# A change to a kernel

A Trainium2 kernel in Tile. Each change is traced through the code before it is run; then its result is given, and at the end why.

## The inputs

From the reference program:

~~~python
D_MODEL = 1024
BATCH = 1
SEQ = 2048
DEPTH = 1
GRID_W = 64
CTX_LEN = 256
D_MIX = D_MODEL
RET_HEADS = 4
RET_DK = 128
RET_DV = 128
RET_W = RET_HEADS * RET_DV
RET_CHUNK = 128
ATT_HEADS = 8
ATT_KV_HEADS = 2
ATT_DH = 64
ATT_W = ATT_HEADS * ATT_DH
ATT_BLOCK = 128
WINDOW = 128
ROPE_BASE = 10000.0
EPS = 1e-6
NEG = -1e30
SPLIT_SIZES = (RET_HEADS * RET_DK, RET_HEADS * RET_DK, RET_W, RET_W,
               ATT_W, ATT_KV_HEADS * ATT_DH, ATT_KV_HEADS * ATT_DH, ATT_W)
IN_COLS = 4 * RET_W + 2 * ATT_W + 2 * ATT_KV_HEADS * ATT_DH
kernel_name = "hymba_retention_swa_sink_prefix_dit"
_drawn_inputs = setup_inputs
def setup_inputs(seed: int = 0) -> dict:
    key = jax.random.key(seed)
    ks = jax.random.split(key, 12)
    f32 = jnp.float32
    x = jax.random.normal(ks[0], (BATCH, SEQ, D_MODEL), f32)
    c = jax.random.normal(ks[1], (BATCH, D_MODEL), f32)
    ctx = jax.random.normal(ks[2], (BATCH, CTX_LEN, D_MODEL), f32)
    c_ctx = jax.random.normal(ks[3], (D_MODEL,), f32)
    w_ada = jax.random.normal(ks[4], (DEPTH, D_MODEL, 3 * D_MODEL), f32) * (0.5 * D_MODEL ** -0.5)
    b_ada = jax.random.normal(ks[5], (DEPTH, 3 * D_MODEL), f32) * 0.02
    w_in = jax.random.normal(ks[6], (DEPTH, D_MODEL, IN_COLS), f32) * (D_MODEL ** -0.5)
    base_logit = jnp.log(2.0 ** (5.0 + jnp.arange(RET_HEADS, dtype=f32)) - 1.0)
    ret_decay_logit = base_logit[None, None, :] + 0.1 * jax.random.normal(ks[7], (DEPTH, 2, RET_HEADS), f32)
    ret_gn_w = 1.0 + 0.02 * jax.random.normal(ks[8], (DEPTH, RET_W), f32)
    att_sink = 0.5 * jax.random.normal(ks[9], (DEPTH, ATT_HEADS), f32)
    w_out = jax.random.normal(ks[10], (DEPTH, D_MIX, D_MODEL), f32) * (D_MIX ** -0.5)
    final_norm_w = 1.0 + 0.02 * jax.random.normal(ks[11], (D_MODEL,), f32)
    return {"x": x, "c": c, "ctx": ctx, "c_ctx": c_ctx, "w_ada": w_ada, "b_ada": b_ada,
            "w_in": w_in, "ret_decay_logit": ret_decay_logit, "ret_gn_w": ret_gn_w,
            "att_sink": att_sink, "w_out": w_out, "final_norm_w": final_norm_w}
def setup_inputs(seed=0):
    import zlib
    import numpy as np
    out = dict(_drawn_inputs(seed))
    spreads = {}
    factors = {'ctx': 3.282, 'b_ada': 3.832, 'ret_gn_w': 8.0, 'att_sink': 8.0, 'final_norm_w': 2.826}
    for name, (base, spread) in spreads.items():
        noise = np.random.default_rng([zlib.crc32(name.encode()), seed]).standard_normal(out[name].shape)
        drawn = base * np.exp(spread * noise) if base else spread * noise
        out[name] = __import__('jax').numpy.asarray(drawn.astype(out[name].dtype))
    for name, factor in factors.items():
        out[name] = (out[name] * factor).astype(out[name].dtype)
    return out
~~~

## The kernel

This version passes the check below. Parts that the changes do not touch are left out, as marked.

~~~python
from contextlib import ExitStack
import concourse.bass as bass
import concourse.tile as tile
from concourse import mybir
from concourse.masks import make_identity
from concourse._compat import with_exitstack
F32 = mybir.dt.float32
F32R = mybir.dt.float32r
BF16 = mybir.dt.bfloat16
AF = mybir.ActivationFunctionType
ALU = mybir.AluOpType
PSUM = bass.MemoryType.PSUM
DRAM = bass.MemoryType.DRAM
P = 128
D = 1024
NK = D // P
SEQ = 2048
NB = SEQ // P
CTX = 256
GT = 512
RH = 4
AH = 8
EPS = 1e-6
NEG = -1e30
CHUNKS = ["rk0", "rv0", "rk1", "rv1", "rq0", "rq1", "kv", "aq0", "aq1", "rg0", "rg1", "ag0", "ag1"]
@with_exitstack
def tile_hymba(
    ctx: ExitStack,
    tc: tile.TileContext,
    xt: bass.AP,
    xn: bass.AP,
    ctxt: bass.AP,
    crow: bass.AP,
    wss: bass.AP,
    wgt: bass.AP,
    win: bass.AP,
    wout: bass.AP,
    par: bass.AP,
    fnw: bass.AP,
    roper: bass.AP,
    ropea: bass.AP,
    tabs: bass.AP,
    out: bass.AP,
):
    nc = tc.nc
    act, dve, pool, pe = nc.scalar, nc.vector, nc.gpsimd, nc.tensor
    const = ctx.enter_context(tc.tile_pool(name="const", bufs=1))
    dram = ctx.enter_context(tc.tile_pool(name="scratch", bufs=1, space=DRAM))
    d_qkv = dram.tile([NB, P, 3, RH, P], F32, name="d_qkv")
    d_aq = dram.tile([NB, P, AH, P], F32, name="d_aq")
    d_k = dram.tile([2, 2, 64, SEQ + CTX], F32, name="d_k")
    d_v = dram.tile([NB + 2, P, 2, P], F32, name="d_v")
    d_g = dram.tile([NB, P, 2, RH, P], F32, name="d_g")
    d_st = dram.tile([NB, P, 2, RH, P], F32, name="d_st")
    ident = const.tile([P, P], F32, name="ident")
    make_identity(nc, ident)
    ones = const.tile([P, P], F32, name="ones")
    dve.memset(ones, 1.0)
    pr = const.tile([P, 54], F32, name="pr")
    nc.sync.dma_start(pr, par)
    nbada = const.tile([P, 24], F32, name="nbada")
    dve.tensor_copy(nbada, pr[:, 24:48])
    lg = const.tile([P, 8], F32, name="lg")
    wdec = const.tile([P, 16], F32, name="wdec")
    wctx = const.tile([P, 16], F32, name="wctx")
    gC = const.tile([P, 8], F32, name="gC")
    nsink = const.tile([P, 8], F32, name="nsink")
    EPSV = (EPS, EPS * P)
    epst = const.tile([P, 2, 1], F32, name="epst")
    for i in range(2):
        dve.memset(epst[:, i], EPSV[i])
    hp = ctx.enter_context(tc.tile_pool(name="hp", bufs=2))
    def big(name, shape):
        if name in ("h2", "h0"):
            return hx.tile(shape, F32R, tag="big", name=name)
        return hp.tile(shape, F32R, tag="big", name=name)
    def rounded(dst, src, eng="pool"):
        if eng == "pool":
            pool.tensor_scalar(dst, src, 1.0, 0.0, op0=ALU.mult, op1=ALU.add)
        elif eng == "act":
            act.activation(dst, src, AF.Copy)
        else:
            dve.tensor_copy(dst, src)
    def inv_sqrt(tiles, src, scale, eps, shape):
        y, a = tiles
        act.activation(a, src, AF.Ln, bias=epst[:, eps], scale=scale)
        act.activation(y, a, AF.Exp, scale=-0.5)
        dve.scalar_tensor_tensor(a, src, EPSV[eps] / scale, y, op0=ALU.add, op1=ALU.mult)
        dve.scalar_tensor_tensor(a, a, -0.5 * scale, y, op0=ALU.mult, op1=ALU.mult)
        dve.scalar_tensor_tensor(y, a, 1.5, y, op0=ALU.add, op1=ALU.mult)
        return y
    p1 = ExitStack()
    ld = p1.enter_context(tc.tile_pool(name="ld", bufs=7))
    tp = p1.enter_context(tc.tile_pool(name="tp", bufs=8))
    wp = p1.enter_context(tc.tile_pool(name="wp", bufs=2))
    hx = p1.enter_context(tc.tile_pool(name="hx", bufs=1))
    pacc = p1.enter_context(tc.tile_pool(name="pacc", bufs=5, space=PSUM))
    ptp = p1.enter_context(tc.tile_pool(name="ptp", bufs=3, space=PSUM))
    def tmp(name, shape=(P, GT), dt=F32):
        return tp.tile(list(shape), dt, tag="t", name=name)
    sh = const.tile([P, NK, 2], F32, name="sh")
    sc = const.tile([P, NK, 2], F32, name="sc")
    acc2 = const.tile([P, NK, 2, 2], F32, name="acc2")
    def lnexp():
        tc.keep_in_program_order(act.preload_act_table_set("natural_log_exp_and_others"))
    def load_x(src, n, name):
        tiles = []
        per = min(NK, 1024 // n)
        for i in range(NK // per):
            t = ld.tile([P, per, n], F32, tag="ld", name=f"{name}_{i}")
            nc.sync.dma_start(t, src[:, i * per : (i + 1) * per, :])
            tiles.append(t)
        return [tiles[k // per][:, k % per, :] for k in range(NK)]
    def stats(xk, n, name):
        acc = None
        for k in range(NK):
            sq = tmp(f"sq_{name}_{k}")[:, :n]
            act.activation(sq, xk[k], AF.Square)
            if acc is not None:
                dve.tensor_tensor(sq, sq, acc, op=ALU.add)
            acc = sq
        ps = ptp.tile([P, GT], F32, tag="tp", name=f"ss_{name}")[:, :n]
        pe.matmul(ps, ones, acc, start=True, stop=True)
        lnexp()
        return inv_sqrt([tmp(f"{c}_{name}")[:, :n] for c in "ra"], ps, 1.0 / D, 0, [P, n])
    def silu_row(pl, i, **kw):
        t = pl.tile([P, D], F32, name=f"crow{i}", **kw)
        nc.sync.dma_start(t, crow[i])
        act.activation(t, t, AF.Silu)
        return t
    def ada(pl, tag, row, kc, which):
        for j, dst in enumerate((sh, sc)):
            w = pl.tile([P, D], F32, tag=tag, name=f"wss{which}_{kc}_{j}")
            nc.sync.dma_start(w, wss[kc][:, j, :])
            a = acc2[:, kc, which, j : j + 1]
            dve.scalar_tensor_tensor(w, w, 1.0, row, op0=ALU.mult, op1=ALU.mult, accum_out=a)
            dve.tensor_scalar(
                dst[:, kc, which : which + 1], a, nbada[:, 8 * j + kc : 8 * j + kc + 1], float(j), op0=ALU.add, op1=ALU.add
            )
    def modulate(x, which, ht, k, hi="pool"):
        act.activation(x, x, AF.Identity, bias=sh[:, k, which : which + 1], scale=sc[:, k, which : which + 1])
        rounded(ht[:, 0, k, :], x, hi)
        dve.tensor_tensor(ht[:, 1, k, :], x, ht[:, 0, k, :], op=ALU.subtract)
    H = {}
    def prep(g):
        xk = load_x(xt[g], GT, f"x{g}")
        r = stats(xk, GT, f"x{g}")
        H[g] = big(f"h{g}", [P, 2, NK, GT])
        for k in range(NK):
            dve.tensor_tensor(xk[k], xk[k], r, op=ALU.mult)
            modulate(xk[k], 0, H[g], k)
    def prep_ctx():
        xk = load_x(ctxt, CTX, "xc")
        r = stats(xk, CTX, "xc")
        for k in range(NK):
            dve.tensor_tensor(xk[k], xk[k], r, op=ALU.mult)
        row = silu_row(ld, 1, tag="ld")
        for k in range(NK):
            ada(ld, "ld", row, k, 1)
            modulate(xk[k], 1, hc, k)
    def decays():
        lnexp()
        t8 = tmp("t8", (P, 8))
        act.activation(t8, pr[:, 0:8], AF.Abs)
        e8 = tmp("e8", (P, 8))
        act.activation(e8, t8, AF.Exp, scale=-1.0)
        u8 = tmp("u8", (P, 8))
        dve.tensor_scalar(u8, e8, 1.0, None, op0=ALU.add)
        d8 = tmp("d8", (P, 8))
        dve.tensor_scalar(d8, u8, 1.0, None, op0=ALU.subtract)
        dve.tensor_tensor(d8, e8, d8, op=ALU.subtract)
        q8 = tmp("q8", (P, 8))
        dve.reciprocal(q8, u8)
        dve.tensor_tensor(d8, d8, q8, op=ALU.mult)
        act.activation(u8, u8, AF.Ln)
        dve.tensor_tensor(u8, u8, d8, op=ALU.add)
        dve.tensor_scalar(t8, pr[:, 0:8], 0.0, None, op0=ALU.min)
        dve.tensor_tensor(lg, t8, u8, op=ALU.subtract)
        dve.tensor_scalar(nsink, pr[:, 8:16], -1.0, None, op0=ALU.mult)
        for h in range(RH):
            for dr in range(2):
                lc = lg[:, 4 * dr + h : 4 * dr + h + 1]
                act.activation(wdec[:, 2 * h + dr : 2 * h + dr + 1], pr[:, 48 + dr : 49 + dr], AF.Exp, scale=lc)
                for t in range(2):
                    o = 8 * t + 2 * h + dr
                    e = 50 + 2 * t + dr
                    act.activation(wctx[:, o : o + 1], pr[:, e : e + 1], AF.Exp, scale=lc)
        act.activation(gC, lg, AF.Exp, scale=float(P))
    def load_w(name, uid, parts=(0, 1), w=None, lo="dve"):
        ci = CHUNKS.index(name)
        if w is None:
            w = wp.tile([P, 2, NK, 256], F32R, tag="w", name=f"w_{uid}")
        for i in parts:
            raw = ld.tile([P, 4, 256], F32, tag="ld", name=f"wr_{uid}_{i}")
            nc.sync.dma_start(raw, win[ci][:, 4 * i : 4 * i + 4, :])
            for j in range(2):
                ks = slice(4 * i + 2 * j, 4 * i + 2 * j + 2)
                r2 = raw[:, 2 * j : 2 * j + 2, :]
                rounded(w[:, 0, ks, :], r2)
                (pool if lo == "pool" else dve).tensor_tensor(w[:, 1, ks, :], r2, w[:, 0, ks, :], op=ALU.subtract)
        return w
    PASSES = ((0, 0), (0, 1), (1, 0))
    def cols_by_tok(w, c0, ht, n, name):
        ps = pacc.tile([P, GT], F32, tag="acc", name=name)[:, :n]
        for k in range(NK):
            for i, (a, b) in enumerate(PASSES):
                pe.matmul(
                    ps,
                    w[:, a, k, c0 : c0 + P],
                    ht[:, b, k, :],
                    start=(k == 0 and i == 0),
                    stop=(k == NK - 1 and i == 2),
                )
        return ps
    def tok_by_cols(w, ht, t, name):
        ps = pacc.tile([P, GT], F32, tag="acc", name=name)[:, :256]
        for k in range(NK):
            for i, (a, b) in enumerate(PASSES):
                pe.matmul(
                    ps,
                    ht[:, a, k, t * P : (t + 1) * P],
                    w[:, b, k, :],
                    start=(k == 0 and i == 0),
                    stop=(k == NK - 1 and i == 2),
                )
        return ps
    def rope(p1_, p2_, tab, name):
        c, s = tab[:, 0, :], tab[:, 1, :]
        m = [tmp(f"m{i}_{name}") for i in range(4)]
        dve.tensor_tensor(m[0], p1_, c, op=ALU.mult)
        dve.tensor_tensor(m[1], p2_, s, op=ALU.mult)
        dve.tensor_tensor(m[2], p1_, s, op=ALU.mult)
        dve.tensor_tensor(m[3], p2_, c, op=ALU.mult)
        dve.tensor_tensor(m[0], m[0], m[1], op=ALU.subtract)
        dve.tensor_tensor(m[2], m[2], m[3], op=ALU.add)
        return m[0], m[2]
    def split(src, name, n=GT, np_=P):
        hi = tmp(f"hi_{name}", dt=F32R)[:np_, :n]
        lo = tmp(f"lo_{name}", dt=F32R)[:np_, :n]
        rounded(hi, src)
        dve.tensor_tensor(lo, src, hi, op=ALU.subtract)
        return hi, lo
    tabs_sb = {}
    def rope_tab(kind, g):
        key = (kind, g)
        if key not in tabs_sb:
            t = rp.tile([P, 2, GT], F32, tag="rope", name=f"rope_{kind}{g}")
            nc.sync.dma_start(t, (roper if kind == "r" else ropea)[:, :, g * GT : (g + 1) * GT])
            tabs_sb[key] = t
        return tabs_sb[key]
    def store_ret(y, which, pair, half, g):
        for j in range(2):
            nc.sync.dma_start(
                d_qkv[4 * g : 4 * g + 4, 64 * half : 64 * half + 64, which, 2 * pair + j, :].rearrange(
                    "b d t -> d b t"
                ),
                y[64 * j : 64 * j + 64, :].rearrange("d (b t) -> d b t", b=4),
            )
    KN = {}
    RB = {}
    later = []
    def flush():
        while later:
            later.pop(0)()
    def do_rk(pair, g, ps, kind):
        y = rope(ps[0], ps[1], rope_tab("r", g), f"{kind}{pair}{g}")
        for half in range(2):
            store_ret(y[half], 0 if kind == "rq" else 1, pair, half, g)
        if kind == "rk":
            kn = kp.tile([P, 4, 2, 2, 64], F32, tag="kn", name=f"kn{pair}{g}", bufs=2)
            KN[(pair, g)] = kn
            later.append(lambda: key_rows(pair, g, y, kn))
    def key_rows(pair, g, y, kn):
            for bp in range(2):
                pt = ptp.tile([P, 2, 2, 2, 64], F32, tag="tp", name=f"pk{pair}{g}{bp}")
                for bb in range(2):
                    for half in range(2):
                        t0 = (2 * bp + bb) * P
                        pe.transpose(
                            pt[:, bb, half].rearrange("p h d -> p (h d)"), y[half][:, t0 : t0 + P], ident
                        )
# ... lines 282 to 285 left out
    def weighted(src, wcol, pair, base, name):
        vw = up.tile([P, 2, 2, P], F32, tag="vw", name=name)
        for hh in range(2):
            for dr in range(2):
                o = base + 2 * (2 * pair + hh) + dr
                act.activation(vw[:, hh, dr, :], src[:, hh * P : (hh + 1) * P], AF.Copy, scale=wcol[:, o : o + 1])
        return vw
    def do_rv(pair, g, w):
        for t in range(3, -1, -1):
            b = 4 * g + t
            ps = tok_by_cols(w, H[g], t, f"rv{pair}_{b}")
            flush()
            v = up.tile([P, 2, P], F32, tag="v", name=f"v{pair}_{b}")
            dve.tensor_copy(v.rearrange("p h e -> p (h e)"), ps)
            nc.sync.dma_start(d_qkv[b, :, 2, 2 * pair : 2 * pair + 2, :], v)
            vw = weighted(ps, wdec, pair, 0, f"vw{pair}_{b}")
            later.append(lambda pair=pair, g=g, t=t, vw=vw: states(pair, g, t, vw))
    def states(pair, g, t, vw):
        b = 4 * g + t
        pu = ptp.tile([P, 2, 2, P], F32, tag="tp", name=f"u{pair}_{b}")
        kn = KN[(pair, g)]
        for hh in range(2):
            pe.matmul(
                pu[:, hh].rearrange("p a e -> p (a e)"),
                kn[:, t, hh].rearrange("p s d -> p (s d)"),
# ... lines 311 to 316 left out
        uf = up.tile([P, 2, P], F32, tag="uf", name=f"uf{pair}_{b}")
        act.activation(uf, pu[:, :, 0, :], AF.Copy)
        nc.sync.dma_start(d_st[b, :, 0, 2 * pair : 2 * pair + 2, :], uf)
        if b:
            nrb = up.tile([P, 2, P], F32, tag="rb", name=f"rb{pair}_{b}", bufs=3)
# ... lines 322 to 327 left out
    CK = {}
    def ctx_rk(pair, w):
        ck = kp.tile([P, 2, 2, 2, 64], F32, tag="ck", name=f"ck{pair}", bufs=1)
        for t in range(2):
            ps = tok_by_cols(w, hc, t, f"crk{pair}{t}")
            flush()
            act.activation(
                ck[:, t].rearrange("p h s d -> p s h d"), ps.rearrange("p (s h d) -> p s h d", s=2, h=2), AF.Copy
            )
        CK[pair] = ck
    def ctx_rv(pair, w):
        vws = []
        for t in range(2):
            ps = tok_by_cols(w, hc, t, f"crv{pair}{t}")
            flush()
            vws.append(weighted(ps, wctx, pair, 8 * t, f"cvw{pair}{t}"))
        later.append(lambda: ctx_states(pair, vws))
    def ctx_states(pair, vws):
        pu = ptp.tile([P, 2, 2, P], F32, tag="tp", name=f"cu{pair}")
# ... lines 347 to 355 left out
        rb = up.tile([P, 2, P], F32, tag="rb", name=f"rb{pair}_i", bufs=3)
# ... lines 357 to 359 left out
    sfw = const.tile([P, RH, P], F32, name="sfw")
    def store_k(y, half, c0, n, name):
        for kv in range(2):
            for hl in range(2):
                nc.sync.dma_start(
                    d_k[kv, hl, 32 * half : 32 * half + 32, c0 : c0 + n],
                    y[hl][32 * kv : 32 * kv + 32, :].bitcast(F32),
                )
    def store_v(vt, n, b0, name):
        for t in range(n // P):
            pt = ptp.tile([P, GT], F32, tag="tp", name=f"pv{name}{t}")[:, :P]
            pe.transpose(pt, vt[:, t * P : (t + 1) * P], ident)
            vv = up.tile([P, 2, 2, 64], F32R, tag="vv", name=f"vv{name}{t}")
            src = pt.rearrange("p (v d) -> p v d", v=2)
            act.activation(vv[:, :, 0, :], src, AF.Copy)
            dve.tensor_tensor(vv[:, :, 1, :], src, vv[:, :, 0, :], op=ALU.subtract)
            nc.sync.dma_start(d_v[b0 + t], vv.rearrange("p v s d -> p v (s d)").bitcast(F32))
    def do_kv(g, w):
# ... lines 378 to 386 left out
        dve.tensor_tensor(m[0], m[0], m[1], op=ALU.subtract)
        dve.tensor_tensor(m[2], m[2], m[3], op=ALU.add)
        for half in range(2):
            store_k(split(m[2 * half], f"{name}{half}", np_=64), half, g * GT, GT, name)
        pv = cols_by_tok(w, P, H[g], GT, f"av{g}")
        vt = tmp(f"vt{g}")
        act.activation(vt, pv, AF.Copy)
        later.append(lambda: store_v(vt, GT, 4 * g, f"x{g}"))
    def ctx_kv(w):
        pk = cols_by_tok(w, 0, hc, CTX, "cak")
        flush()
        for half in range(2):
            kt = tmp(f"ck{half}")[:64, :CTX]
            act.activation(kt, pk[64 * half : 64 * half + 64], AF.Copy)
            store_k(split(kt, f"ck{half}", n=CTX, np_=64), half, SEQ, CTX, "ck")
        pv = cols_by_tok(w, P, hc, CTX, "cav")
        vt = tmp("vtc")[:, :CTX]
        act.activation(vt, pv, AF.Copy)
        later.append(lambda: store_v(vt, CTX, NB, "c"))
    def do_aq(gq, g, ps):
        y = rope(ps[0], ps[1], rope_tab("a", g), f"aq{gq}{g}")
        for half in range(2):
            sp = split(y[half], f"aq{gq}{g}{half}")
            for hl in range(2):
                for j in range(4):
                    r0 = 64 * hl + 32 * half
                    nc.sync.dma_start(
                        d_aq[4 * g : 4 * g + 4, r0 : r0 + 32, 4 * gq + j, :].rearrange("b d t -> d b t"),
                        sp[hl][32 * j : 32 * j + 32, :].rearrange("d (b t) -> d b t", b=4).bitcast(F32),
                    )
    def do_gate(which, idx, g, ps):
        t = tmp(f"g{which}{idx}{g}")
        act.activation(t, ps, AF.Silu)
        nc.sync.dma_start(
            d_g[4 * g : 4 * g + 4, :, which, idx, :].rearrange("b d t -> d b t"),
            t.rearrange("d (b t) -> d b t", b=4),
        )
    WG = []
    wbits = {}
    def gate_row():
        cr = silu_row(ld, 0, tag="ld")
        gcol = const.tile([P, NK], F32, name="gcol")
        gbc = ld.tile([P, D], F32, tag="ld", name="gbc")
        for k in range(NK):
            wg = ld.tile([P, D], F32, tag="ld", name=f"wgt{k}")
            nc.sync.dma_start(wg, wgt[k])
            dve.scalar_tensor_tensor(
                wg, wg, 1.0, cr, op0=ALU.mult, op1=ALU.mult, accum_out=gcol[:, k : k + 1]
            )
        dve.tensor_tensor(gcol, gcol, nbada[:, 16:24], op=ALU.add)
        for k in range(NK):
            dg = tmp(f"dg{k}")[:, :P]
            dve.tensor_scalar(dg, ident, gcol[:, k : k + 1], None, op0=ALU.mult)
            pg = ptp.tile([P, GT], F32, tag="tp", name=f"pg{k}")[:, :P]
            pe.matmul(pg, ones, dg, start=True, stop=True)
            dve.tensor_copy(gbc[:, k * P : (k + 1) * P], pg)
        wbits["gbc"] = gbc
    def wout_rows(i):
        rows = []
        for k in range(4):
            kk = 4 * i + k
            f = ld.tile([P, D], F32, tag="ld", name=f"wf{kk}")
            nc.sync.dma_start(f, wout[kk])
            dve.scalar_tensor_tensor(
                f, f, pr[:, 16 + kk : 17 + kk], wbits["gbc"], op0=ALU.mult, op1=ALU.mult
            )
            rows.append(f)
        return rows
    def wout_split(i, rows):
        wt = big(f"wg{i}", [P, 4, 2, D])
        for k, f in enumerate(rows):
            for n in range(2):
                s = slice(n * GT, (n + 1) * GT)
                rounded(wt[:, k, 0, s], f[:, s])
                dve.tensor_tensor(wt[:, k, 1, s], f[:, s], wt[:, k, 0, s], op=ALU.subtract)
        WG.append(wt)
    C2 = {}
    def window(b):
        slots = sorted((x % 3, x) for x in (b - 1, b, b + 1) if 0 <= x < NB)
        return slots, [x - b + 1 for _, x in slots]
    def tables():
        c2 = ctx.enter_context(tc.tile_pool(name="c2", bufs=1, side="right", reuse_waits="tile"))
        def new(n, shape, dt=F32):
            C2[n] = c2.tile(shape, dt, name=n)
            return C2[n]
        new("kwin", [P, 2, 2, 3, P], F32R)
        kctx = new("kctx", [P, 2, 2, CTX], F32R)
        vctx = new("vctx", [P, 2, 2, P], F32R)
        for dup in range(2):
            nc.sync.dma_start(
                kctx[64 * dup : 64 * dup + 64].bitcast(F32),
                d_k[:, :, :, SEQ : SEQ + CTX].rearrange("v s d t -> d v s t"),
            )
        for t in range(2):
            nc.sync.dma_start(vctx[:, t].bitcast(F32), d_v[NB + t])
        fw = new("fw", [P, D])
        nc.sync.dma_start(fw, fnw)
        tb = ld.tile([P, 6, P], F32, tag="ld", name="tb")
        nc.sync.dma_start(tb, tabs)
        dmat = new("dmat", [P, RH, P])
        decq = new("decq", [P, 2, RH, P])
        for h in range(RH):
            t = tmp(f"td{h}", (P, P))
            dve.tensor_scalar(t, tb[:, 0, :], lg[:, h : h + 1], None, op0=ALU.mult)
            dve.scalar_tensor_tensor(t, tb[:, 1, :], lg[:, 4 + h : 5 + h], t, op0=ALU.mult, op1=ALU.add)
            act.activation(dmat[:, h, :], t, AF.Exp)
            for dr in range(2):
                act.activation(decq[:, dr, h, :], tb[:, 2 + dr, :], AF.Exp, scale=lg[:, 4 * dr + h : 4 * dr + h + 1])
        msk = new("msk", [P, 5, 640], BF16)
        pool.memset(msk, 0.0)
        for i, b in enumerate((3, 1, 2, 0, NB - 1)):
            for s, o in enumerate(window(b)[1]):
                if o != 1:
                    dve.tensor_copy(msk[:, i, s * P : (s + 1) * P], tb[:, 4 + o // 2, :])
    def unit(name, g, w):
        kind, idx = name[:2], int(name[-1]) if name[-1].isdigit() else 0
        if g == "c":
            {"rk": lambda: ctx_rk(idx, w), "rv": lambda: ctx_rv(idx, w), "kv": lambda: ctx_kv(w)}[kind]()
        elif kind == "rv":
            do_rv(idx, g, w)
        elif kind == "kv":
            do_kv(g, w)
        elif kind in ("rg", "ag"):
            for c in range(2):
                ps = cols_by_tok(w, c * P, H[g], GT, f"{name}{g}{c}")
                flush()
                do_gate(0 if kind == "rg" else 1, 2 * idx + c, g, ps)
        else:
            finish(name, g, [cols_by_tok(w, c * P, H[g], GT, f"{name}{g}{c}") for c in range(2)])
    def finish(name, g, ps):
        flush()
        if name[:2] == "aq":
            do_aq(int(name[-1]), g, ps)
        else:
            do_rk(int(name[-1]), g, ps, name[:2])
    ps0 = ExitStack()
    st0 = ps0.enter_context(tc.tile_pool(name="st0", bufs=6, side="right"))
    row0 = silu_row(st0, 0, tag="row", bufs=1)
    xk3 = load_x(xt[3], GT, "x3")
    r3 = stats(xk3, GT, "x3")
    for k in range(NK):
        pool.tensor_tensor(xk3[k], xk3[k], r3, op=ALU.mult)
    H[3] = big("h3", [P, 2, NK, GT])
    w0 = w1 = None
    first = [pacc.tile([P, GT], F32, tag="acc", name=f"first{i}") for i in range(4)]
    for k in range(NK):
        ada(st0, "ada", row0, k, 0)
        if k % 4 == 0:
            w0 = load_w("rq0", "s0", (k // 4,), w0, lo="pool")
            w1 = load_w("rq1", "s1", (k // 4,), w1, lo="pool")
        modulate(xk3[k], 0, H[3], k, hi="act")
        for i in range(4):
            w, c0 = (w0, w1)[i // 2], P * (i % 2)
            for q, (a, b) in enumerate(PASSES):
                pe.matmul(
                    first[i], w[:, a, k, c0 : c0 + P], H[3][:, b, k, :],
                    start=(k == 0 and q == 0), stop=(k == NK - 1 and q == 2),
                )
    ps0.close()
    pr1 = ExitStack()
    rp = pr1.enter_context(tc.tile_pool(name="rp", bufs=2, side="right"))
    kp = pr1.enter_context(tc.tile_pool(name="kp", bufs=2, side="right"))
    up = pr1.enter_context(tc.tile_pool(name="up", bufs=2, side="right"))
    finish("rq0", 3, first[0:2])
    finish("rq1", 3, first[2:4])
    wa = load_w("rg0", "s2")
    unit("rg0", 3, wa)
    prep(2)
    wb = load_w("rg1", "s3")
    unit("rg1", 3, wb)
    decays()
    hc = big("hc", [P, 2, NK, CTX])
    prep_ctx()
    unit("rg1", 2, wb)
    unit("rg0", 2, wa)
    for name, gs in (
        ("rq0", (2,)), ("rq1", (2,)), ("rk0", ("c", 3, 2)), ("rv0", ("c", 3, 2)), ("rk1", ("c", 3, 2)),
        ("rv1", ("c", 3, 2)), ("kv", ("c", 3, 2)), ("aq0", (3, 2)), ("aq1", (3, 2)),
    ):
        w = load_w(name, f"b{name}")
        for g in gs:
            unit(name, g, w)
        if name == "kv":
            prep(1)
    wa, wb = load_w("ag0", "bag0"), load_w("ag1", "bag1")
    unit("ag0", 2, wa)
    unit("ag1", 2, wb)
    prep(0)
    unit("ag0", 3, wa)
    unit("ag1", 3, wb)
    for name in ("rq0", "rq1", "rk0", "rv0", "rk1", "rv1", "kv", "aq0", "aq1", "rg0", "rg1"):
        w = load_w(name, f"a{name}")
        if name == "rg0":
            pr1.close()
            tables()
            gate_row()
            wout_split(0, wout_rows(0))
        if name == "rg1":
            rows1 = wout_rows(1)
        for g in (1, 0):
            unit(name, g, w)
    wa, wb = load_w("ag0", "aag0"), load_w("ag1", "aag1")
    unit("ag0", 1, wa)
    unit("ag1", 1, wb)
    wout_split(1, rows1)
    unit("ag0", 0, wa)
    unit("ag1", 0, wb)
    flush()
    p1.close()
    l2 = ctx.enter_context(tc.tile_pool(name="l2", bufs=2, reuse_waits="tile"))
    s2 = ctx.enter_context(tc.tile_pool(name="s2", bufs=2, reuse_waits="tile"))
    pS = ctx.enter_context(tc.tile_pool(name="pS", bufs=1, space=PSUM, reuse_waits="tile"))
    pw = ctx.enter_context(tc.tile_pool(name="pw", bufs=6, space=PSUM, reuse_waits="tile"))
    kwin, kctx, vctx, msk, dmat, decq, fw = (C2[n] for n in ("kwin", "kctx", "vctx", "msk", "dmat", "decq", "fw"))
    def bank(name, shape=(P, RH, P)):
        return pw.tile(list(shape), F32, tag="w", name=name)
    VW, QKV, ST, AQ, GR, GA, XB, MR, MA, PB, RF, NT = ({} for _ in range(12))
    def load_kv(b):
        if b >= NB:
            return
        for kv in range(2):
            for dup in range(2):
                nc.sync.dma_start(
                    kwin[64 * dup : 64 * dup + 64, kv, :, b % 3, :].bitcast(F32),
                    d_k[kv, :, :, b * P : (b + 1) * P].rearrange("s d t -> d s t"),
                )
        v = l2.tile([P, 2, P], F32R, tag="v", name=f"vwin{b}", bufs=4)
        nc.sync.dma_start(v.bitcast(F32), d_v[b])
        VW[b] = v
    def load_ret(b):
        if b >= NB:
            return
        QKV[b] = l2.tile([P, 3, RH, P], F32, tag="qkv", name=f"qkv{b}")
        nc.sync.dma_start(QKV[b], d_qkv[b])
        ST[b] = l2.tile([P, 2, RH, P], F32, tag="st", name=f"st{b}")
        nc.sync.dma_start(ST[b], d_st[b])
        GR[b] = l2.tile([P, RH, P], F32, tag="gr", name=f"gr{b}")
        nc.sync.dma_start(GR[b], d_g[b, :, 0])
    def load_att(b):
        if b >= NB:
            return
        AQ[b] = l2.tile([P, AH, P], F32R, tag="aq", name=f"aq{b}")
        nc.sync.dma_start(AQ[b].bitcast(F32), d_aq[b])
    def load_late(b):
        if b >= NB:
            return
        GA[b] = l2.tile([P, RH, P], F32, tag="ga", name=f"ga{b}")
        nc.sync.dma_start(GA[b], d_g[b, :, 1])
        XB[b] = l2.tile([P, D], F32, tag="xb", name=f"xb{b}")
        nc.sync.dma_start(XB[b], xn[b * P : (b + 1) * P, :])
    def att_head(b, kv, j):
# ... lines 638 to 644 left out
        if j == 0:
            PB[(b, kv)] = (
                s2.tile([P, 4, 640], F32, tag="pb", name=f"p{b}_{kv}"),
                s2.tile([P, 3, 4], F32, tag="m4", name=f"m4{b}_{kv}"),
            )
        pb, m4 = PB[(b, kv)]
        psc = pS.tile([P, 1024], F32, tag="S", name=f"S{b}_{h}")
# ... lines 652 to 667 left out
    def att_norm(b, kv):
        n = len(window(b)[0]) * P + CTX
        pb, m4 = PB[(b, kv)]
        es = s2.tile([P, 4], F32, tag="es", name=f"es{b}_{kv}")
        dve.tensor_tensor(es, m4[:, 1], pr[:, 8 + 4 * kv : 12 + 4 * kv], op=ALU.add)
        act.activation(es, es, AF.Exp)
        dve.tensor_tensor(es, es, m4[:, 2], op=ALU.add)
        dve.reciprocal(es, es)
        for j in range(4):
            pool.tensor_scalar(pb[:, j, 0:n], pb[:, j, 0:n], es[:, j : j + 1], 0.0, op0=ALU.mult, op1=ALU.add)
    PO, PH = {}, {}
    def att_t(b, kv, kt):
        pb = PB[(b, kv)][0]
        ppt = bank(f"pt{b}_{kv}_{kt}")
        for j in range(4):
            pe.transpose(ppt[:, j], pb[:, j, kt * P : (kt + 1) * P], ident)
        phl = s2.tile([P, 2, 4, P], F32R, tag="phl", name=f"phl{b}_{kv}_{kt}", bufs=2)
        act.activation(phl[:, 0], ppt, AF.Copy)
        dve.tensor_tensor(phl[:, 1], ppt, phl[:, 0], op=ALU.subtract)
        PH[kt] = phl
    def att_v(b, kv, kt):
        slots = window(b)[0]
        nkt = len(slots) + 2
        if kt == 0:
            PO[kv] = bank(f"o{b}_{kv}")
        vt = VW[slots[kt][1]][:, kv, :] if kt < len(slots) else vctx[:, kt - len(slots), kv, :]
        for hl in range(2):
            pe.matmul(
                PO[kv], vt, PH[kt][:, hl], start=(kt == 0 and hl == 0), stop=(kt == nkt - 1 and hl == 1)
            )
    def att_out(b, kv):
        if kv == 0:
            MA[b] = s2.tile([P, 2, RH, P], F32R, tag="ma", name=f"ma{b}")
        ob = s2.tile([64, 4, P], F32, tag="ob", name=f"ob{b}_{kv}", bufs=1)
        act.activation(ob, PO[kv][64:128], AF.Copy)
        mf = s2.tile([P, 2, P], F32, tag="mf", name=f"mf{b}_{kv}")
        for q in range(2):
            dve.tensor_tensor(mf[64 * q : 64 * q + 64], PO[kv][0:64, q::2, :], ob[:, q::2, :], op=ALU.add)
        ks = slice(2 * kv, 2 * kv + 2)
        dve.tensor_tensor(mf, mf, GA[b][:, ks], op=ALU.mult)
        rounded(MA[b][:, 0, ks, :], mf)
        pool.tensor_tensor(MA[b][:, 1, ks, :], mf, MA[b][:, 0, ks, :], op=ALU.subtract)
    RT = {}
    def ret_scores(b):
        q, kT = QKV[b][:, 0], QKV[b][:, 1]
        qd = s2.tile([P, 2, RH, P], F32, tag="qd", name=f"qd{b}", bufs=1)
        for dr in range(2):
            pool.tensor_tensor(qd[:, dr], q, decq[:, dr], op=ALU.mult)
        ps = bank(f"s{b}")
        for h in range(RH):
            pe.matmul(ps[:, h], kT[:, h], q[:, h], start=True, stop=True)
        sd = s2.tile([P, RH, P], F32, tag="sd", name=f"sd{b}", bufs=1)
        dve.tensor_tensor(sd, ps, dmat, op=ALU.mult)
        RT[b] = (qd, sd)
    def ret_values(b):
        qd, sd = RT[b]
        rf, st, v = RF[b], ST[b], QKV[b][:, 2]
        py = bank(f"y{b}")
# ... lines 726 to 734 left out
        bst = s2.tile([P, RH, 6], F32, tag="bst", name=f"bst{b}")
        mv = s2.tile([P, RH, 2], F32, tag="mv", name=f"mv{b}")
# ... lines 737 to 739 left out
        ra = s2.tile([P, 2, RH], F32, tag="ra", name=f"ra{b}")
# ... lines 741 to 745 left out
    def ret_out(b):
        sd = RT[b][1]
        pt = bank(f"yt{b}")
        for h in range(RH):
            pe.transpose(pt[:, h], sd[:, h], ident)
        g = GR[b]
        dve.tensor_tensor(g, pt, g, op=ALU.mult)
        MR[b] = s2.tile([P, 2, RH, P], F32R, tag="mr", name=f"mr{b}", bufs=3)
        rounded(MR[b][:, 0], g)
        pool.tensor_tensor(MR[b][:, 1], g, MR[b][:, 0], op=ALU.subtract)
    PZ = {}
    def proj(b, n2, k):
        if k == 0:
            PZ[n2] = bank(f"pz{b}_{n2}", (P, GT))
        m = (MR if k < RH else MA)[b]
        s = slice(n2 * GT, (n2 + 1) * GT)
        for i, (a, c) in enumerate(PASSES):
            pe.matmul(
                PZ[n2], m[:, a, k % RH, :], WG[k // 4][:, k % 4, c, s],
                start=(k == 0 and i == 0), stop=(k == NK - 1 and i == 2),
            )
        if k == NK - 1:
            dve.tensor_tensor(XB[b][:, s], PZ[n2], XB[b][:, s], op=ALU.add)
    def final(b):
        xb = XB[b]
        ss = s2.tile([P, 1], F32, tag="ss", name=f"ss{b}")
        junk = s2.tile([P, D], F32, tag="qd", name=f"junk{b}", bufs=1)
        act.activation(junk, xb, AF.Square, accum_out=ss)
        ra = s2.tile([P, 2, 1], F32, tag="rz", name=f"rz{b}")
        rz = inv_sqrt((ra[:, 0], ra[:, 1]), ss, 1.0 / D, 0, [P, 1])
        dve.scalar_tensor_tensor(xb, xb, rz, fw, op0=ALU.mult, op1=ALU.mult)
        nc.sync.dma_start(out[b * P : (b + 1) * P, :], xb)
# ... lines 778 to 792 left out
    for t in range(2 * NB):
        b, kv = t // 2, t % 2
# ... lines 795 to 805 left out
        T = lambda k: att_t(b, kv, k) if k < nkt else None
        V = lambda k: att_v(b, kv, k) if k < nkt else None
# ... lines 808 to 844 left out
def _tables(np):
# ... lines 846 to 848 left out
    def axial(half):
        nf = half // 2
        inv = np.power(f(10000.0), -np.arange(nf, dtype=f) / f(nf)).astype(f)
        ang = np.concatenate([rows[:, None] * inv, cols[:, None] * inv], axis=-1).astype(f)
        cs = np.stack([np.cos(ang).T, np.sin(ang).T], axis=1)
        return np.ascontiguousarray(np.tile(cs, (P // half, 1, 1)), dtype=f)
# ... lines 855 to 869 left out
    return axial(64), axial(32), tabs, expo
def _columns(np):
    a = np.arange
    order = []
    for base in (512, 0):
        for pair in range(2):
            order.append([base + (2 * pair + h) * 128 + 64 * s + d for s in range(2) for h in range(2) for d in range(64)])
    rk0, rk1, rq0, rq1 = order
    aq = [
        [2048 + (4 * g + h) * 64 + 32 * s + d for s in range(2) for h in range(4) for d in range(32)] for g in range(2)
    ]
    kv = [2560 + 64 * h + 32 * s + d for s in range(2) for h in range(2) for d in range(32)] + list(range(2688, 2816))
    span = lambda b: list(range(b, b + 256))
    where = {
        "rk0": rk0, "rk1": rk1, "rq0": rq0, "rq1": rq1, "rv0": span(1024), "rv1": span(1280),
        "kv": kv, "aq0": aq[0], "aq1": aq[1], "rg0": span(1536), "rg1": span(1792), "ag0": span(2816), "ag1": span(3072),
    }
    return np.asarray([where[c] for c in CHUNKS])
def kernel(**inputs):
    import numpy as np
    import concourse.bacc as _bacc
    import concourse.tile as _tile
    from concourse import mybir as _mybir
    from concourse.bass_utils import run_bass_kernel_spmd as _run
    g = {n: np.asarray(a) for n, a in inputs.items()}
    x, ctxx = g["x"][0], g["ctx"][0]
    roper, ropea, tabs, expo = _tables(np)
    wa, ba = g["w_ada"][0], g["b_ada"][0]
    rep = lambda v: np.broadcast_to(v.reshape(1, -1), (P, v.size))
    by_k = lambda a: a.reshape(NK, P, *a.shape[1:]).swapaxes(0, 1)
    ss = wa[:, : 2 * D].reshape(D, 2, NK, P).transpose(2, 3, 1, 0)
    par = np.concatenate(
        [
            rep(g["ret_decay_logit"][0]),
            rep(g["att_sink"][0]),
            g["ret_gn_w"][0].reshape(RH, P).T,
            np.ones((P, 4), np.float32),
            ba.reshape(24, P).T,
            expo,
        ],
        axis=1,
    )
    lay = {
        "xt": x.reshape(4, GT, NK, P).transpose(0, 3, 2, 1),
        "xn": x,
        "ctxt": by_k(ctxx.T),
        "crow": np.stack([rep(g["c"][0]), rep(g["c_ctx"])]),
        "wss": ss,
        "wgt": wa[:, 2 * D :].T.reshape(NK, P, D),
        "win": g["w_in"][0][:, _columns(np)].reshape(NK, P, len(CHUNKS), 256).transpose(2, 1, 0, 3),
        "wout": g["w_out"][0].reshape(NK, P, D),
        "par": par,
        "fnw": rep(g["final_norm_w"]),
        "roper": roper,
        "ropea": ropea,
# ... lines 925 to 928 left out
    for name, a in lay.items():
        a = np.ascontiguousarray(a)
        arrays[f"in_{name}"] = a
        args.append(nc.dram_tensor(f"in_{name}", a.shape, _mybir.dt.from_np(a.dtype), kind="ExternalInput").ap())
    args.append(nc.dram_tensor("out_0", (SEQ, D), _mybir.dt.float32, kind="ExternalOutput").ap())
    with _tile.TileContext(nc) as tc:
        tile_hymba(tc, *args)
    r = _run(nc, [arrays], core_ids=[0])
    return np.asarray(r.results[0]["out_0"]).reshape(1, SEQ, D)
~~~

## The check

Each version is built for the chip and then run in the instruction-level simulator with its race detector on. The run must end, and the outputs must be finite and agree with the reference within bounds. A version can fail by a data race, a semaphore race, a deadlock, NaN or inf, wrong values, a read of memory that it has not written, or a refusal by the build. The simulator fills memory that was never written with NaN and refuses most reads of bytes that still belong to an earlier tile. Tile gives a tile its slot at its first write; tiles of one tag take their slots in the order in which the code first writes them, while other ready work may be reordered; a deadlock over slots is found when the kernel is built.

## Change 1, to the kernel above

~~~diff
--- before.py
+++ after.py
@@ -21,6 +21,7 @@
 RH = 4
 AH = 8
 EPS = 1e-6
+NPE = 3
 NEG = -1e30
 CHUNKS = ["rk0", "rv0", "rk1", "rv1", "rq0", "rq1", "kv", "aq0", "aq1", "rg0", "rg1", "ag0", "ag1"]
 @with_exitstack
@@ -31,6 +32,8 @@
     xn: bass.AP,
     ctxt: bass.AP,
     crow: bass.AP,
+    ccol: bass.AP,
+    wsn: bass.AP,
     wss: bass.AP,
     wgt: bass.AP,
     win: bass.AP,
@@ -103,11 +106,11 @@
     acc2 = const.tile([P, NK, 2, 2], F32, name="acc2")
     def lnexp():
         tc.keep_in_program_order(act.preload_act_table_set("natural_log_exp_and_others"))
-    def load_x(src, n, name):
+    def load_x(src, n, name, pl=None, tag="ld"):
         tiles = []
         per = min(NK, 1024 // n)
         for i in range(NK // per):
-            t = ld.tile([P, per, n], F32, tag="ld", name=f"{name}_{i}")
+            t = (pl or ld).tile([P, per, n], F32, tag=tag, name=f"{name}_{i}")
             nc.sync.dma_start(t, src[:, i * per : (i + 1) * per, :])
             tiles.append(t)
         return [tiles[k // per][:, k % per, :] for k in range(NK)]
@@ -125,9 +128,29 @@
         return inv_sqrt([tmp(f"{c}_{name}")[:, :n] for c in "ra"], ps, 1.0 / D, 0, [P, n])
     def silu_row(pl, i, **kw):
         t = pl.tile([P, D], F32, name=f"crow{i}", **kw)
-        nc.sync.dma_start(t, crow[i])
-        act.activation(t, t, AF.Silu)
+        nc.sync.dma_start(t[0:1], crow[i : i + 1])
+        for n in range(2):
+            s = slice(n * GT, (n + 1) * GT)
+            ps = ptp.tile([P, GT], F32, tag="tp", name=f"pc{i}{n}")
+            pe.matmul(ps, ones[0:1], t[0:1, s], start=True, stop=True)
+            act.activation(t[:, s], ps, AF.Silu)
         return t
+    def ada_pe(pl, tag, kc, csil):
+        ps = ptp.tile([P, GT], F32, tag="tp", name=f"ada_{kc}")
+        ws = []
+        for i in range(2):
+            w = pl.tile([P, 4, 256], F32, tag=tag, name=f"wsn_{kc}_{i}")
+            nc.sync.dma_start(w, wsn[kc][:, 4 * i : 4 * i + 4, :])
+            ws.append(w)
+        for j, dst in enumerate((sh, sc)):
+            for k in range(NK):
+                pe.matmul(
+                    ps[:, j : j + 1], ws[k // 4][:, k % 4, j * P : (j + 1) * P], csil[:, k : k + 1],
+                    start=(k == 0), stop=(k == NK - 1),
+                )
+            dve.tensor_scalar(
+                dst[:, kc, 0:1], ps[:, j : j + 1], nbada[:, 8 * j + kc : 8 * j + kc + 1], float(j), op0=ALU.add, op1=ALU.add
+            )
     def ada(pl, tag, row, kc, which):
         for j, dst in enumerate((sh, sc)):
             w = pl.tile([P, D], F32, tag=tag, name=f"wss{which}_{kc}_{j}")
@@ -142,22 +165,25 @@
         rounded(ht[:, 0, k, :], x, hi)
         dve.tensor_tensor(ht[:, 1, k, :], x, ht[:, 0, k, :], op=ALU.subtract)
     H = {}
-    def prep(g):
-        xk = load_x(xt[g], GT, f"x{g}")
+    def prep(g, pl=None, tag="ld"):
+        xk = load_x(xt[g], GT, f"x{g}", pl, tag)
         r = stats(xk, GT, f"x{g}")
         H[g] = big(f"h{g}", [P, 2, NK, GT])
         for k in range(NK):
             dve.tensor_tensor(xk[k], xk[k], r, op=ALU.mult)
             modulate(xk[k], 0, H[g], k)
     def prep_ctx():
-        xk = load_x(ctxt, CTX, "xc")
-        r = stats(xk, CTX, "xc")
-        for k in range(NK):
-            dve.tensor_tensor(xk[k], xk[k], r, op=ALU.mult)
-        row = silu_row(ld, 1, tag="ld")
-        for k in range(NK):
-            ada(ld, "ld", row, k, 1)
-            modulate(xk[k], 1, hc, k)
+        X = {}
+        def begin():
+            X["x"] = load_x(ctxt, CTX, "xc")
+            r = stats(X["x"], CTX, "xc")
+            for k in range(NK):
+                dve.tensor_tensor(X["x"][k], X["x"][k], r, op=ALU.mult)
+            X["row"] = silu_row(ld, 1, tag="ld")
+        def column(k):
+            ada(ld, "ld", X["row"], k, 1)
+            modulate(X["x"][k], 1, hc, k)
+        return [begin] + [lambda k=k: column(k) for k in range(NK)]
     def decays():
         lnexp()
         t8 = tmp("t8", (P, 8))
@@ -243,6 +269,8 @@
     tabs_sb = {}
     def rope_tab(kind, g):
         key = (kind, g)
+        if any(k[0] != kind for k in tabs_sb):
+            tabs_sb.clear()
         if key not in tabs_sb:
             t = rp.tile([P, 2, GT], F32, tag="rope", name=f"rope_{kind}{g}")
             nc.sync.dma_start(t, (roper if kind == "r" else ropea)[:, :, g * GT : (g + 1) * GT])
@@ -259,6 +287,10 @@
     KN = {}
     RB = {}
     later = []
+    spare = []
+    def background(n=1):
+        for _ in range(min(n, len(spare))):
+            spare.pop(0)()
     def flush():
         while later:
             later.pop(0)()
@@ -423,17 +455,22 @@
         )
     WG = []
     wbits = {}
-    def gate_row():
-        cr = silu_row(ld, 0, tag="ld")
-        gcol = const.tile([P, NK], F32, name="gcol")
-        gbc = ld.tile([P, D], F32, tag="ld", name="gbc")
-        for k in range(NK):
+    gcol = const.tile([P, NK], F32, name="gcol")
+    def gate_columns():
+        X = {}
+        def begin():
+            X["row"] = silu_row(ld, 0, tag="ld")
+        def column(k):
             wg = ld.tile([P, D], F32, tag="ld", name=f"wgt{k}")
             nc.sync.dma_start(wg, wgt[k])
             dve.scalar_tensor_tensor(
-                wg, wg, 1.0, cr, op0=ALU.mult, op1=ALU.mult, accum_out=gcol[:, k : k + 1]
-            )
-        dve.tensor_tensor(gcol, gcol, nbada[:, 16:24], op=ALU.add)
+                wg, wg, 1.0, X["row"], op0=ALU.mult, op1=ALU.mult, accum_out=gcol[:, k : k + 1]
+            )
+            if k == NK - 1:
+                dve.tensor_tensor(gcol, gcol, nbada[:, 16:24], op=ALU.add)
+        return [begin] + [lambda k=k: column(k) for k in range(NK)]
+    def gate_row():
+        gbc = ld.tile([P, D], F32, tag="ld", name="gbc")
         for k in range(NK):
             dg = tmp(f"dg{k}")[:, :P]
             dve.tensor_scalar(dg, ident, gcol[:, k : k + 1], None, op0=ALU.mult)
@@ -519,21 +556,32 @@
             do_aq(int(name[-1]), g, ps)
         else:
             do_rk(int(name[-1]), g, ps, name[:2])
+    pr1 = ExitStack()
+    rp = pr1.enter_context(tc.tile_pool(name="rp", bufs=2, side="right"))
     ps0 = ExitStack()
-    st0 = ps0.enter_context(tc.tile_pool(name="st0", bufs=6, side="right"))
-    row0 = silu_row(st0, 0, tag="row", bufs=1)
+    st0 = ps0.enter_context(tc.tile_pool(name="st0", bufs=5, side="right"))
+    csil = const.tile([P, NK], F32, name="csil")
+    nc.sync.dma_start(csil, ccol)
+    act.activation(csil, csil, AF.Silu)
+    row0 = silu_row(tp, 0, tag="row", bufs=1)
     xk3 = load_x(xt[3], GT, "x3")
     r3 = stats(xk3, GT, "x3")
-    for k in range(NK):
-        pool.tensor_tensor(xk3[k], xk3[k], r3, op=ALU.mult)
     H[3] = big("h3", [P, 2, NK, GT])
     w0 = w1 = None
     first = [pacc.tile([P, GT], F32, tag="acc", name=f"first{i}") for i in range(4)]
     for k in range(NK):
-        ada(st0, "ada", row0, k, 0)
-        if k % 4 == 0:
-            w0 = load_w("rq0", "s0", (k // 4,), w0, lo="pool")
-            w1 = load_w("rq1", "s1", (k // 4,), w1, lo="pool")
+        if k < NPE:
+            ada_pe(st0, "ada", k, csil)
+        else:
+            ada(st0, "ada", row0, k, 0)
+        if k == 0:
+            w0 = load_w("rq0", "s0", (0,), w0, lo="pool")
+        (dve if k < 2 else pool).tensor_tensor(xk3[k], xk3[k], r3, op=ALU.mult)
+        if k == 0:
+            w1 = load_w("rq1", "s1", (0,), w1, lo="pool")
+        if k == 3:
+            w0 = load_w("rq0", "s0", (1,), w0, lo="pool")
+            w1 = load_w("rq1", "s1", (1,), w1, lo="pool")
         modulate(xk3[k], 0, H[3], k, hi="act")
         for i in range(4):
             w, c0 = (w0, w1)[i // 2], P * (i % 2)
@@ -542,30 +590,30 @@
                     first[i], w[:, a, k, c0 : c0 + P], H[3][:, b, k, :],
                     start=(k == 0 and q == 0), stop=(k == NK - 1 and q == 2),
                 )
+    wa = load_w("rg0", "s2", w=big("wrg0", [P, 2, NK, 256]), lo="pool")
+    prep(2, st0, "ada")
     ps0.close()
-    pr1 = ExitStack()
-    rp = pr1.enter_context(tc.tile_pool(name="rp", bufs=2, side="right"))
-    kp = pr1.enter_context(tc.tile_pool(name="kp", bufs=2, side="right"))
-    up = pr1.enter_context(tc.tile_pool(name="up", bufs=2, side="right"))
+    kp = pr1.enter_context(tc.tile_pool(name="kp", bufs=2, side="right", reuse_waits="tile"))
+    up = pr1.enter_context(tc.tile_pool(name="up", bufs=2, side="right", reuse_waits="tile"))
     finish("rq0", 3, first[0:2])
     finish("rq1", 3, first[2:4])
-    wa = load_w("rg0", "s2")
     unit("rg0", 3, wa)
-    prep(2)
     wb = load_w("rg1", "s3")
     unit("rg1", 3, wb)
     decays()
+    unit("rg0", 2, wa)
+    unit("rg1", 2, wb)
     hc = big("hc", [P, 2, NK, CTX])
-    prep_ctx()
-    unit("rg1", 2, wb)
-    unit("rg0", 2, wa)
+    spare += prep_ctx()
+    spare += gate_columns()
     for name, gs in (
-        ("rq0", (2,)), ("rq1", (2,)), ("rk0", ("c", 3, 2)), ("rv0", ("c", 3, 2)), ("rk1", ("c", 3, 2)),
-        ("rv1", ("c", 3, 2)), ("kv", ("c", 3, 2)), ("aq0", (3, 2)), ("aq1", (3, 2)),
+        ("rq0", (2,)), ("rq1", (2,)), ("aq0", (3, 2)), ("aq1", (3, 2)), ("rk0", ("c", 3, 2)), ("rv0", ("c", 3, 2)),
+        ("rk1", ("c", 3, 2)), ("rv1", ("c", 3, 2)), ("kv", ("c", 3, 2)),
     ):
         w = load_w(name, f"b{name}")
         for g in gs:
             unit(name, g, w)
+            background(2 if name[1] == "q" else 1)
         if name == "kv":
             prep(1)
     wa, wb = load_w("ag0", "bag0"), load_w("ag1", "bag1")
@@ -579,12 +627,13 @@
         if name == "rg0":
             pr1.close()
             tables()
-            gate_row()
-            wout_split(0, wout_rows(0))
+        for g in (1, 0):
+            unit(name, g, w)
+            if name == "rg0" and g == 1:
+                gate_row()
+                wout_split(0, wout_rows(0))
         if name == "rg1":
             rows1 = wout_rows(1)
-        for g in (1, 0):
-            unit(name, g, w)
     wa, wb = load_w("ag0", "aag0"), load_w("ag1", "aag1")
     unit("ag0", 1, wa)
     unit("ag1", 1, wb)
@@ -913,7 +962,9 @@
         "xt": x.reshape(4, GT, NK, P).transpose(0, 3, 2, 1),
         "xn": x,
         "ctxt": by_k(ctxx.T),
-        "crow": np.stack([rep(g["c"][0]), rep(g["c_ctx"])]),
+        "crow": np.stack([g["c"][0], g["c_ctx"]]),
+        "ccol": g["c"][0].reshape(NK, P).T,
+        "wsn": wa[:, : 2 * D].reshape(NK, P, 2, NK, P)[:, :, :, :NPE].transpose(3, 1, 0, 2, 4).reshape(NPE, P, NK, 2 * P),
         "wss": ss,
         "wgt": wa[:, 2 * D :].T.reshape(NK, P, D),
         "win": g["w_in"][0][:, _columns(np)].reshape(NK, P, len(CHUNKS), 256).transpose(2, 1, 0, 3),
~~~

### Trace

1. Hunks in diff order.
   - `NPE = 3`; new arguments `ccol`, `wsn`.
   - `load_x` and `prep` take a pool and tag.
   - `silu_row` loads one row, broadcasts it by a K=1 matmul into `ptp`, and applies Silu from PSUM.
   - `ada_pe` makes columns 0 to 2 on TensorE in one `ptp` bank.
   - `prep_ctx` and `gate_columns` become lists for `spare`; `background` pops them.
   - `rope_tab` clears its cache when the kind changes; `gcol` moves up in `const`.
   - `rp` opens before `st0`; `st0` goes from 6 to 5 buffers; `row0` moves to `tp` with tag "row"; `csil` joins `const`.
   - `wrg0` takes a `big` slot; `prep(2)` uses `st0`; `kp`/`up` get `reuse_waits`.
   - Unit order changes; the `crow`, `ccol` and `wsn` host layouts change.

2. `silu_row`: `crow` is now (2, 1024), so `crow[i : i + 1]` is (1, 1024), matching `t[0:1]`. Matmul `ones[0:1]` (K=1, M=128) by `t[0:1, s]` (N=512) fills one bank. `act.activation(t[:, s], ps, AF.Silu)` then writes every partition of the half. Does n=0 destroy the source of n=1? It writes columns 0..511 only; n=1 reads 512..1023. All 128 rows are written before `ada` reads `row`.

3. `csil[p,k]` is the Silu of c[128k+p], loaded from `ccol`, which is `g["c"][0].reshape(NK, P).T`. `wsn` is reshaped to (k, p, j, kc, m), cut to kc<3 and transposed to (kc, p, k, j, m), giving (3, 128, 8, 256). Slice `j * P : (j + 1) * P` with `ws[k // 4][:, k % 4]` contracts over p and k for column kc. Group j=1 starts after group j=0 has stopped; the Trainium skill's PSUM page says `first_mm` clears bits, not data, so column 0 survives. The DVE read of column 0 and PE's write of column 1 share a bank, which Tile serializes. For k=0..2 `sh[:, k, 0:1]` is written here, for 3..7 by `ada`; `modulate` reads after either. Values are sound.

4. Argument order: `crow, ccol, wsn, wss` in the signature and in `lay`. They match.

5. `spare` has 9+9=18 entries. Pops: rq0 2, rq1 2 (4), aq0 2×2 (8), aq1 2×2 (12), rk0 3 (15), rv0 3 (18). The last context column is entry 9, popped in aq1's first unit, before `ctx_rk` reads `hc`. Entry 18 adds `nbada` to `gcol`, long before `gate_row`. Both reads find written data.

6. `ld` has 7 slots. Two context tiles and one row are held while `load_w` and `ada` rotate through the other 4. Later only the gate row is held, and its last reader is entry 18, before `prep(1)` asks for 4 slots. At the end `gbc` plus 4 rows is 5 of 7, and `rows1` keeps 4, leaving 3 for raws. No cycle appears.

7. `hp` has 2 slots: h3 and wrg0; hc takes wrg0's slot after `unit("rg0", 2, wa)`; h1 takes hc's after kv; wg0 takes h3's after `unit("ag1", 3, wb)`; wg1 takes h1's after `unit("ag1", 1, wb)`. Each release precedes the next write in code. In `wp`, `s3` follows w0 and the loop's first w follows w1. That order closes it.

8. `rope_tab`: with 2 slots, the kinds run r3 r2, a3 a2, r3 r2, then a for kv. Clearing stops an old handle from being returned for a later read, which would keep its slot held while the other kind's tiles need one. In the old cache order the r3 handle would have been two allocations old by rk0, so the clear is needed and present.

9. Space. `row0 = silu_row(tp, 0, tag="row", bufs=1)` adds a [P, 1024] F32 tag, 4096 bytes, to `tp`, which stays open until `p1.close()`; formerly that row lived in `st0` and went away at `ps0.close()`. Does the right side still fit? Left pools in bytes per partition: hp 2×32768 = 65536; ld 7×4096 = 28672; tp 8×2048+4096 = 20480; wp 2×16384 = 32768; hx 32768. Sum 180224.

10. `const`, padded to 32: ident 512, ones 512, pr 224, nbada 96, lg 32, wdec 64, wctx 64, gC 32, nsink 32, epst 32, sh 64, sc 64, acc2 128, sfw 2048, gcol 32, csil 32. Sum 3968.

11. Prologue right side: rp 2×4096 = 8192, st0 5×4096 = 20480, together 28672. Total 180224+3968+28672 = 212864. The Trainium skill's SBUF page gives 224 KiB less 16 KiB of DMA scratch, about 208 KiB, or 212992. This phase fits by 128 bytes.

12. After `ps0.close()`: rp 8192; kp is kn 2×4096 plus ck 2048 = 10240; up is v 2×1024, vw 2×2048, uf 2×1024, rb 3×1024, vv 2×1024 = 13312. Right side 31744. Total 180224+3968+31744 = 215936, which is 2944 over 212992.

13. Does the same count refuse the passing code? There tp is 16384 and csil is absent: 176128+3936+31744 = 211808, inside by 1184. So the count agrees with the earlier version and the extra 4096+32 bytes is what crosses the line. Unseen lines can only add tags, not remove these.

14. Could the row slot be reused inside `tp`? Pool slots are per tag, and "row" is distinct from "t"; nothing after the prologue gives that tag back while `tp` is open. `reuse_waits="tile"` on `kp` and `up` concerns bytes of closed pools, and `tp` is not closed.

15. `tables()` phase: c2 is kwin 6144, kctx 4096, vctx 2048, fw 4096, dmat 2048, decq 4096, msk 6400 = 28928. With 180224+3968 the total is 213120, over by 128. It points the same way.

16. Weighing: values, slot order and PSUM use hold on the printed lines. The one fault found is certain on every schedule: with `row` kept in `tp`, the pools `rp`, `kp` and `up` need about 2.9 KiB more per partition than remains, so the build is expected to refuse for lack of SBUF space. The residual doubt is the exact usable size, stated only as about 208 KiB.

Verdict before the run: the build refuses it (chance of passing: 20 in 100).

### Result

The version was refused by the build.

~~~text
ValueError: Not enough space for pool "st0" with 20 kb per partition, max_allocated=0 in MemoryType.SB. There was 19.96875 kb per partition left
  Pool allocated at kernel.py:562
  line 986, in kernel: tile_hymba(tc, *args)
~~~

## Trying a fix

The message says that pool `st0` asks 20 kb, its five 4096-byte buffers, and 19.96875 kb, or 20448 bytes, was left: 32 short. Step 11 expected 128 to spare, so about 160 bytes escape its count if 212992 is the limit, likely in unprinted lines. The change added `rp` (8192) beneath `st0` and put `row0` in `tp` (4096), while `st0` gave back only one buffer and its row. One buffer fewer would pass this line, but step 12's excess would then stop `kp` and `up`, since `tp` stays open. This repair ends the row at `ps0.close()` and still shrinks the prologue: row back in `st0`, and four "ada" buffers, exactly what `prep(2, st0, "ada")` holds at once.

~~~diff
--- before.py
+++ after.py
@@ -560,9 +560,9 @@
     rp = pr1.enter_context(tc.tile_pool(name="rp", bufs=2, side="right"))
     ps0 = ExitStack()
-    st0 = ps0.enter_context(tc.tile_pool(name="st0", bufs=5, side="right"))
+    st0 = ps0.enter_context(tc.tile_pool(name="st0", bufs=4, side="right"))
     csil = const.tile([P, NK], F32, name="csil")
     nc.sync.dma_start(csil, ccol)
     act.activation(csil, csil, AF.Silu)
-    row0 = silu_row(tp, 0, tag="row", bufs=1)
+    row0 = silu_row(st0, 0, tag="row", bufs=1)
     xk3 = load_x(xt[3], GT, "x3")
     r3 = stats(xk3, GT, "x3")
~~~

With the uncounted 160 bytes included, the prologue needs 208928 of 212992. After `ps0.close()` the total is 212000, leaving 992, and the `tables()` phase needs 209184. Four "ada" slots hold the four tiles of `prep(2)`, whose waits fall on earlier `ada` reads, so no slot cycle appears. The remaining risk is a fault behind the space refusal: the reordered units, the wait mode of `kp` and `up`, or the PSUM use of `ada_pe`. Chance of passing: 83 in 100.

The patched version passed the check.

The run confirms that the patched version builds and passes; not run on a chip. Neither changed line was run alone. By the count both are needed: five "ada" buffers with the row in `st0` would need 213024 bytes in the prologue, and four with the row in `tp` would still leave `up` too large. These counts take the printed tiles plus 160 bytes for the rest, and some lines between are left out. The patch cures the shortage and gives up one "ada" buffer. The cause's "stop `kp` and `up`" is false for `kp`: with the row in `tp`, `kp` would reach 202784 bytes and only `up` 216096. By the same count, opening `rp` after `ps0.close()` is another place to mend, with the row in `st0`; that was not run.

## Why change 1 failed

The rule, that a pool must fit the bytes still free per partition when it is opened, comes from the message. A pool's bytes come back only when it is closed. Before the change the lines were protected by `ps0.close()`, which ended `st0`, with the row in it, before `rp`, `kp` and `up` were opened.

On a chip. The build refuses this version, so no program exists and nothing reaches a chip.

The trace in hindsight. Steps 9 and 12 found the extra "row" tag in `tp`, which by the count would overfill SBUF when `up` is opened. When `st0` is opened the row costs 4096 bytes in either pool; there the early `rp` takes the room.

Step 11 is false: "This phase fits by 128 bytes". The build names `st0`, which is opened before `kp` and `up`. Step 16 therefore places the refusal wrongly, with "the pools `rp`, `kp` and `up` need about 2.9 KiB more per partition than remains". The printed sums imply a budget of 212832 bytes. Against it, the later overrun would be 3104 bytes, a case that was not run, and the margins of steps 13 and 15 become 1024 bytes inside and 288 over.

Step 8's "then a for kv" rests on left-out lines of `do_kv`. Its "two allocations old" is a miscount: r2, a3 and a2 all come after r3, which makes three; the clear is needed all the same. The refusal settles the doubt about the usable size only for this build.

To carry over. When a change moves a tile to a pool that lives longer, opens another pool earlier, or adds a tag or a buffer, add up the bytes per partition at each pool opening in code order, with each open pool at its full size. Treat a margin of about a hundred bytes under an approximate limit as undecided.
